# A change to a kernel

A Trainium2 kernel in raw Bass. Each change is traced through the code before it is run; then its result is given, and at the end why.

## The inputs

From the reference program:

~~~python
D_MODEL = 1024
BATCH = 1
SEQ = 512
DEPTH = 2
D_FF = 2816
EPS = 1e-6
ROPE_THETA = 10000.0
Q_BLOCK = 128
N_BRANCH = 3
SB_HEADS = 8
SB_HD = 64
MLA_HEADS = 8
MLA_NOPE = 64
MLA_ROPE = 32
MLA_V = 64
MLA_Q_LORA = 256
MLA_KV_LORA = 128
NSA_HEADS = 8
NSA_GROUPS = 2
NSA_REP = NSA_HEADS // NSA_GROUPS
NSA_HD = 64
CMP_LEN = 32
CMP_STRIDE = 16
CMP_HIDDEN = 128
SLC_LEN = 64
SLC_TOPK = 16
SLC_Q_CHUNK = 64
WIN = 512
FORCE_SCORE = 1e3
NEG_INF = -1e30
SB_W = SB_HEADS * SB_HD
NSA_KV_W = NSA_GROUPS * NSA_HD
IN_SIZES = (SB_W, SB_W, SB_W,
            MLA_Q_LORA, MLA_KV_LORA, MLA_ROPE,
            NSA_HEADS * NSA_HD,
            NSA_KV_W, NSA_KV_W, NSA_KV_W, NSA_KV_W, NSA_KV_W, NSA_KV_W,
            N_BRANCH * NSA_HEADS,
            N_BRANCH * D_MODEL)
N_IN = sum(IN_SIZES)
DEPTH_2 = 1
D_MIX = D_MODEL
GDN_HEADS = 4
GDN_DK = 128
GDN_DV = 128
MLSTM_HEADS = 4
MLSTM_DK = 128
MLSTM_DV = 128
N_DIR = 2
CONV_K = 5
CHUNK = 64
PEER_HEADS = 8
PEER_NKEYS = 128
def setup_inputs(seed=0):
    out = dict(first_inputs(seed))
    for name, value in second_inputs(seed + 1).items():
        if name != "x":
            out[name + "_2"] = value
    return out
def setup_inputs(seed=0):
    import zlib
    import numpy as np
    out = dict(_drawn_inputs(seed))
    spreads = {}
    factors = {'mla_q_norm': 4.257,
     'mla_kv_norm': 3.027,
     'mla_qk_gain_q': 4.301,
     'mla_qk_gain_k': 4.314,
     'nsa_q_gain': 4.6,
     'nsa_k_gain': 4.614,
     'gdn_norm_g_2': 17.104,
     'mlstm_i_bias_2': 31.639,
     'mlstm_norm_g_2': 21.248,
     'norm2_g_2': 9.908,
     'normf_g_2': 7.479}
    for name, (base, spread) in spreads.items():
        noise = np.random.default_rng([zlib.crc32(name.encode()), seed]).standard_normal(out[name].shape)
        drawn = base * np.exp(spread * noise) if base else spread * noise
        out[name] = __import__('jax').numpy.asarray(drawn.astype(out[name].dtype))
    for name, factor in factors.items():
        out[name] = (out[name] * factor).astype(out[name].dtype)
    return out
~~~

## The kernel

This version passes the check below. Parts that the changes do not touch are left out, as marked.

~~~python
from contextlib import ExitStack
import concourse.bass as bass
import numpy as np
from concourse import mybir
F32 = mybir.dt.float32
BF16 = mybir.dt.bfloat16
F32R = mybir.dt.float32r
U32 = mybir.dt.uint32
ALU = mybir.AluOpType
ACT = mybir.ActivationFunctionType
AX = mybir.AxisListType
P = 128
SEQ = 512
TB = SEQ // P
D = 1024
DK = D // P
D_FF = 2816
EPS = 1e-6
# ... lines 19 to 33 left out
    def sem(self, name):
        s = self.taken[0].enter_context(self.nc.semaphore(name))
        self.taken[1].append(s)
        return s
# ... lines 38 to 40 left out
    def next_stage(self):
        self.past[0].close()
        self.past, self.taken = self.taken, (ExitStack(), [])
# ... lines 44 to 47 left out
            def _(sp):
                self.zero_past(sp)
# ... lines 50 to 52 left out
    def link(instruction):
        count[0] += 1
        instruction.then_inc(sem, 1)
        engine.wait_ge(sem, count[0])
# ... lines 57 to 63 left out
    nc.tensor.matmul(out, left[0], right[0], start=start, stop=False)
    nc.tensor.matmul(out, left[0], right[1], start=False, stop=False)
    return nc.tensor.matmul(out, left[1], right[0], start=False, stop=stop)
# ... lines 67 to 88 left out
    nc.vector.tensor_scalar(m.mean, m.bank[:, 0, :], 1.0 / D, EPS, ALU.mult, ALU.add).then_inc(s["mean_ready"], 1)
# ... lines 90 to 102 left out
    def __init__(self, m, gain, chunks, hi, lo, to=None):
# ... lines 104 to 159 left out
    nc.vector.tensor_scalar(m.root, m.bank[:, 7, :], 1.0 / D, EPS, ALU.mult, ALU.add).then_inc(s["mean_ready"], 1)
# ... lines 161 to 165 left out
        tokens, to = slice(t * P, (t + 1) * P), m.bank[:, 6, t:t + 1]
        nc.tensor.matmul(to, m.square_sum[:, tokens], m.ones[:, 0:1], start=True, stop=False)
        last = nc.tensor.matmul(to, m.squares[1][:, tokens], m.ones[:, 0:1], start=False, stop=True)
# ... lines 169 to 174 left out
    nc.vector.tensor_scalar(m.rate_tok, m.bank[:, 6, 0:TB], 1.0 / D, EPS, ALU.mult, ALU.add).then_inc(s["mean_ready"], 1)
# ... lines 176 to 180 left out
def ffn(core, m, name, entry, leaving, wi_dram, wo_dram):
    nc = core.nc
    FK = D_FF // P
# ... lines 184 to 193 left out
    product = hidden[:, FK * SEQ:].rearrange("p (k t) -> p k t", k=FK)
# ... lines 195 to 204 left out
    s, left = enter_steps(core, name), leave_steps(core, name)
    up_loaded, up_hi_ready, up_ready, a_done, a_scaled, b_done, b_scaled, silu_done, product_ready, hidden_hi_ready, hidden_ready = (
        [core.sem(f"{name}_{n}{i}") for i in range(UP)] for n in (
            "up_loaded", "up_hi_ready", "up_ready", "a_done", "a_scaled", "b_done", "b_scaled", "silu_done", "product_ready",
            "hidden_hi_ready", "hidden_ready"))
# ... lines 210 to 369 left out
HEADS, HD, GROUPS = 8, 64, 2
HW = HEADS * HD
Q_LORA, KV_LORA, ROPE = 256, 128, 32
QK_MLA = HD + ROPE
KV_W = GROUPS * HD
BRANCHES = 3
# ... lines 376 to 386 left out
N_CMP = (SEQ - CMP_LEN) // CMP_STRIDE + 1
# ... lines 388 to 404 left out
    qk_loaded, qk_hi_ready, qk_ready, qk_done, qk_copied = (
        [core.sem(f"{n}{i}") for i in range(QK_SLOTS)] for n in ("qk_loaded", "qk_hi_ready", "qk_ready", "qk_done", "qk_copied"))
# ... lines 407 to 548 left out
def per_head(ap, width):
    return ap.rearrange("p (h one) -> p h one", one=1).broadcast_to([ap.shape[0], ap.shape[1], width])
def mla_prepare(core, m, uq_dram, ukv_dram, norm_dram, gain_dram):
    nc = core.nc
    NQ, NKV = HEADS * QK_MLA, HEADS * 2 * HD
# ... lines 554 to 558 left out
    q_tok, k_tok = ([place[:, i * NQ:(i + 1) * NQ] for place in places] for i in range(2))
    key_scales = [m.small[:, 240 + 8 * i:248 + 8 * i] for i in range(2)]
    turn = m.z[:, 7168 - 1024:7168 - 1024 + 4 * HEADS * ROPE].rearrange("p (n h c) -> p n h c", n=4, h=HEADS)
    squares = m.square.rearrange("p a b -> p (a b)")
# ... lines 563 to 567 left out
    squared, root_in, rooted = core.sem("mla_squared"), core.sem("mla_root_in"), core.sem("mla_rooted")
    latent_ready, turned, latent_copied = (core.sem(f"mla_latent_{n}") for n in ("ready", "turned", "copied"))
# ... lines 570 to 577 left out
        def _(sp):
            sp.dma_start(gains, norm_dram.rearrange("a p c -> (a p) c")).then_inc(loaded, 16)
            sp.dma_start(head_gain, gain_dram.rearrange("a p c -> (a p) c")).then_inc(loaded, 16)
            sp.dma_start(m.w[:, 8192:8192 + 2 * NQ], uq_dram.rearrange("a p c -> (a p) c")).then_inc(weights_loaded, 16)
            sp.dma_start(w_ukv, ukv_dram.rearrange("a p c -> (a p) c")).then_inc(weights_loaded, 16)
            core.zero_past(sp)
# ... lines 584 to 697 left out
        def _(pool):
            link = chained(pool, pool_chain)
            pool.wait_ge(loaded, 32)
            for t in range(TB):
                k = k_tok[t % 2].rearrange("p (h c) -> p h c", h=HEADS)
                pool.wait_ge(key_scale, t + 1)
                link(nc.gpsimd.tensor_tensor(k, k, per_head(key_scales[t % 2], QK_MLA), ALU.mult))
                link(nc.gpsimd.tensor_tensor(k, k, spread(head_gain[:, QK_MLA:], HEADS), ALU.mult))
                rotate(nc.gpsimd, link, k, t, turn[:, 2:4]).then_inc(k_ready, 1)
                pool.wait_ge(k_ready, t + 1)
def attention(core, m, name, q_of, branches, mask, out, stick=False, extra=None, fetched=None, input_gain=None):
# ... lines 709 to 715 left out
    SBANK, TBANK, OBANK = 0, 4, 6
# ... lines 717 to 719 left out
    pv_done, o_copied, chain, x_hi_ready, first_loaded = (
        core.sem(f"{name}_{n}") for n in ("pv_done", "o_copied", "chain", "x_hi_ready", "first_loaded"))
# ... lines 722 to 730 left out
        def _(sp):
            if fetched is not None:
                sp.dma_start(*fetched).then_inc(first_loaded, 16)
            core.zero_past(sp)
            if fetched is not None:
                sp.wait_ge(first_loaded, 16)
# ... lines 737 to 749 left out
            def turn(n):
                b = units[n][0]
                pe.wait_ge(ready, 2 * (n + 1))
                if n >= 1:
                    pe.wait_ge(p_copied_act, n)
                    pe.wait_ge(p_copied_dve, n)
                for e in range(2):
                    for kb in range(b + 1):
                        last = nc.tensor.transpose(m.bank[:, TBANK + e, kb * P:(kb + 1) * P], probs[:, n % RING, e, kb * P:(kb + 1) * P],
                                                   m.ident[:])
                    last.then_inc(p_turned, 1)
# ... lines 761 to 874 left out
            def _(pool):
                for n in range(UNITS):
                    keys = keys_at(n)
                    slot = n % RING
                    for e in range(2):
                        pool.wait_ge(max_done, 2 * n + e + 1)
                        if n >= RING:
                            pool.wait_ge(p_turned, 2 * (n - RING) + e + 1)
                        nc.gpsimd.tensor_tensor(probs[:, slot, e, 0:keys], m.odds[:, slot, e, 0:keys], m.left[:, slot, e, 1:keys + 1],
                                                ALU.mult).then_inc(ready, 1)
# ... lines 885 to 919 left out
def nsa_prepare(core, m, w1_dram, small_dram, gain_dram):
# ... lines 921 to 925 left out
    KH = 2 * GROUPS
    q_tok = m.z[:, 0:HW]
    k_tok = m.z[:, 512:512 + KH * HD]
# ... lines 929 to 937 left out
    squares = m.square.rearrange("p a b -> p (a b)")
# ... lines 939 to 944 left out
    squared, summed, mean_ready, rooted, scales_ready = (
        core.sem(f"nsa_{n}") for n in ("squared", "summed", "mean_ready", "rooted", "scales_ready"))
    q_ready, k_ready, turned, copied = (core.sem(f"nsa_{n}") for n in ("q_ready", "k_ready", "turned", "copied"))
    cmp_turned, windows_ready, hidden_done, hidden_ready, cmp_done = (
        core.sem(f"nsa_cmp_{n}") for n in ("turned", "windows_ready", "hidden_done", "hidden_ready", "done"))
# ... lines 950 to 955 left out
        def _(sp):
            sp.dma_start(m.nsa_small[:], small_dram.rearrange("a p c -> (a p) c")).then_inc(small_loaded, 16)
            sp.dma_start(m.w[:, 0:2 * HID], w1_dram.rearrange("a p c -> (a p) c")).then_inc(w1_loaded, 16)
            core.zero_past(sp)
# ... lines 960 to 1122 left out
    turned, copied, scaled, chain = (core.sem(f"cmp_{n}") for n in ("turned", "copied", "scaled", "chain"))
    with nc.Block() as block:
        @block.sync
        def _(sp):
            core.zero_past(sp)
# ... lines 1128 to 1146 left out
        def _(act):
            act.wait_ge(less_max, 1)
            nc.scalar.activation(m.z[:, 0:2 * WIDE], m.z[:, 0:2 * WIDE], ACT.Exp).then_inc(exp_done, 1)
            for b in range(TB):
                for e in range(2):
                    act.wait_ge(turned, 2 * b + e + 1)
                    i = (b * 2 + e) * HH
                    nc.scalar.copy(turned_p[:, i:i + HH, :], m.bank[0:N_CMP, 2 * (b % 2) + e, :]
                                   .rearrange("p (h t) -> p h t", h=HH)).then_inc(copied, 1)
# ... lines 1156 to 1183 left out
def merge(core, m, gain, leaving, gate_dram, out_dram):
# ... lines 1185 to 1205 left out
    left = leave_steps(core, "merge")
# ... lines 1207 to 1213 left out
    first_hi, first_ready, o_hi_ready, o_ready, y_made, y_hi_ready, y_ready, chain = (
        core.sem(f"merge_{n}") for n in ("first_hi", "first_ready", "o_hi_ready", "o_ready", "y_made", "y_hi_ready", "y_ready",
                                         "chain"))
    def raw_slot(u):
        return (u + 1) % RAW
    with nc.Block() as block:
# ... lines 1220 to 1331 left out
        def _(dve):
# ... lines 1333 to 1341 left out
            def gated(n, b):
# ... lines 1343 to 1407 left out
    m.left = m.w[:, 6144:6144 + 6 * (SEQ + 1)].rearrange("p (n e k) -> p n e k", n=3, e=2)
# ... lines 1409 to 1464 left out
    m.scratch = core.sbuf("scratch", [P, 2048])
    m.square = m.scratch[:, 0:2 * SEQ].rearrange("p (n t) -> p n t", n=2)
    m.root = m.scratch[:, 2 * SEQ:3 * SEQ]
    m.square_sum = m.scratch[:, 0:SEQ]
    m.squares = [m.root, m.scratch[:, SEQ:2 * SEQ]]
    m.mean = m.scratch[:, 3 * SEQ:4 * SEQ]
    m.gain = core.sbuf("gain", [P, DK])
    m.ones = core.sbuf("ones", [P, P])
    m.small = core.sbuf("small", [P, 256])
# ... lines 1474 to 1481 left out
    m.ident, m.causal, m.strict = c["ident"], c["causal"], c["strict"]
# ... lines 1483 to 1490 left out
    m.bank = core.ctx.enter_context(nc.psum_tensor("bank", [P, 8, SEQ], F32))
# ... lines 1492 to 1495 left out
    left = leave_steps(core, "start")
    with nc.Block() as block:
        @block.sync
        def _(sp):
            for c in range(DK):
                sp.dma_start(m.x[:, c, :], a["x"][:, c, :]).then_inc(x_loaded[c], 16)
                if c == 0:
                    for l in range(LAYERS):
                        for n, name in enumerate(("ffn1_norm", "mix_norm", "ffn2_norm")):
                            sp.dma_start(m.gains[:, 3 * l + n, :], a[name][l]).then_inc(gains_loaded, 16)
                    sp.dma_start(m.gains[:, 3 * LAYERS, :], a["norm1_2"]).then_inc(gains_loaded, 16)
            leave_sync(sp, leaving, left)
            sp.dma_start(m.const[:], a["const"]).then_inc(const_loaded, 16)
        @block.scalar
        def _(act):
            act.wait_ge(gains_loaded, 16 * (3 * LAYERS + 1))
            leave_scalar(nc, act, m, leaving, left)
        @block.vector
        def _(dve):
            nc.vector.memset(m.ones[:], 1.0)
            dve.wait_ge(gains_loaded, 16 * (3 * LAYERS + 1))
            def update(c):
                dve.wait_ge(x_loaded[c], 16)
                dve.sem_inc(left["x_ready"], 1)
            leave_vector(nc, dve, m, leaving, left, update)
            dve.wait_ge(const_loaded, 16)
            nc.vector.tensor_copy(m.ident_bf[:], m.ident)
            nc.vector.tensor_scalar(m.ident_neg[:], m.ident, -1.0, None, ALU.mult)
            nc.vector.tensor_copy(m.causal_bf[:], m.causal)
            nc.vector.tensor_copy(m.strict_bf[:], m.strict)
def lay_out_first(i):
    f = lambda n: np.asarray(i[n])
    L = LAYERS
# ... lines 1529 to 1538 left out
    gates = w_in[:, :, n_tok:].reshape(L, DK, P, BRANCHES, DK, P).transpose(0, 4, 3, 2, 1, 5).reshape(L, DK, BRANCHES, P, -1)
# ... lines 1540 to 1565 left out
GH = 4
CONV_K = 5
N_FM = 28
FM_AT = dict(gq=0, gk=4, gv=8, gz=12, mo=16, mq=20, mk=24)
KINDS = dict(a=0, b=1, i=2, f=3)
GATE_ROWS = 36
BACK = 32
DIRS = 2
GATE_C = len(KINDS) * GATE_ROWS
def gate_row(d, h):
    return d * BACK + h
def second_projection(core, m, a, entry):
# ... lines 1578 to 1587 left out
    loaded, hi_ready, ready, done, copied = (
# ... lines 1589 to 1593 left out
    with nc.Block() as block:
# ... lines 1595 to 1609 left out
        def _(pe):
# ... lines 1611 to 1628 left out
            for u in range(V_UNITS):
                i = u % SLOTS
                pe.wait_ge(ready[i], rounds + u // SLOTS)
                for j in range(2):
                    k = 2 * u + j
                    part = slice(j * SEQ, (j + 1) * SEQ)
                    for t in range(TB):
                        tokens = slice(t * P, (t + 1) * P)
# ... lines 1637 to 1640 left out
            for t in range(TB):
                tokens = slice(t * P, (t + 1) * P)
# ... lines 1643 to 1698 left out
def gate_rows(core, m):
# ... lines 1700 to 1703 left out
    ones = m.scratch[0:GATE_ROWS, 2 * SEQ:3 * SEQ]
    less = m.scratch[0:GATE_ROWS, 3 * SEQ:4 * SEQ]
    dt_bias, a_log, i_bias, f_bias = (m.gdn_small[0:GATE_ROWS, i:i + 1] for i in range(4))
    turned, biased, rate, soft_done = (core.sem(f"rows_{n}") for n in ("turned", "biased", "rate", "soft_done"))
    act_chain, chain, ready, back, selected = (core.sem(f"rows_{n}") for n in ("act_chain", "chain", "ready", "back", "selected"))
# ... lines 1709 to 1711 left out
        def _(sp):
            core.zero_past(sp)
        @block.tensor
        def _(pe):
            for bank, kind in enumerate(("a", "i", "f")):
                for t in range(TB):
                    last = nc.tensor.transpose(m.bank[0:GATE_ROWS, bank, t * P:(t + 1) * P],
                                               m.gates[:, t, KINDS[kind] * GATE_ROWS:(KINDS[kind] + 1) * GATE_ROWS], m.ident)
                last.then_inc(turned, 1)
            pe.wait_ge(ready, 3)
            for kind, src in enumerate((G, shift, xf)):
                for t in range(TB):
                    last = nc.tensor.transpose(m.bank[:, 3 + kind, t * GATE_ROWS:(t + 1) * GATE_ROWS],
                                               src[:, t * P:(t + 1) * P], m.ident[0:GATE_ROWS, 0:GATE_ROWS])
            last.then_inc(back, 1)
        @block.scalar
        def _(act):
            link = chained(act, act_chain)
            for i, x in enumerate((xa, xf)):
                act.wait_ge(biased, i + 1)
                link(nc.scalar.activation(soft[i], x, ACT.Abs))
                link(nc.scalar.activation(soft[i], soft[i], ACT.Exp, scale=-1.0))
                nc.scalar.activation(soft[i], soft[i], ACT.Ln, bias=1.0).then_inc(soft_done, 1)
            nc.scalar.activation(m.rate[0:GATE_ROWS, :], a_log, ACT.Exp).then_inc(rate, 1)
            nc.scalar.activation(m.beta, m.gates[:, :, GATE_ROWS:2 * GATE_ROWS], ACT.Sigmoid)
# ... lines 1737 to 1775 left out
def mlstm(core, m):
# ... lines 1777 to 1783 left out
    spread_done, score_done, decay_done, weighed, read_m = (
        core.sem(f"ml_{n}") for n in ("spread_done", "score_done", "decay_done", "weighed", "read_m"))
    pv_done, out_read, least_done, convolved, chain = (
        core.sem(f"ml_{n}") for n in ("pv_done", "out_read", "least_done", "convolved", "chain"))
    units = [(h, d) for h in range(GH) for d in range(DIRS)]
    MBANK, SBANK, OBANK = 0, 2, 4
    def queries(d, sb):
        return slice(sb * P, SEQ) if d == 0 else slice(0, (sb + 1) * P)
    with nc.Block() as block:
        @block.sync
        def _(sp):
            core.zero_past(sp)
        @block.tensor
        def _(pe):
# ... lines 1798 to 1811 left out
            for n, (h, d) in enumerate(units):
# ... lines 1813 to 1822 left out
                for sb in range(TB):
# ... lines 1824 to 1827 left out
                    nc.tensor.matmul(m.bank[:, SBANK + i % 2, q], m.fm[:, FM_AT["mk"] + h, sb * P:(sb + 1) * P],
                                     m.fm[:, FM_AT["mq"] + h, q], start=True, stop=True).then_inc(score_done, 1)
# ... lines 1830 to 1833 left out
        def _(act):
            nc.scalar.activation(least, m.bm_tok, ACT.Exp, scale=-1.0).then_inc(least_done, 1)
            for n, (h, d) in enumerate(units):
                act.wait_ge(spread_done, n + 1)
# ... lines 1838 to 1849 left out
        def _(dve):
            link = chained(dve, chain)
            dve.wait_ge(least_done, 1)
            def divide(n):
                h, d = units[n]
                for pair in range(2):
# ... lines 1856 to 1863 left out
                    to = out if d == 0 else part
                    nc.vector.tensor_tensor(to, bank[:, :, 0:P], per_head(x, P), ALU.mult).then_inc(out_read, 1)
# ... lines 1866 to 1883 left out
class OutWeights:
    SLOTS = 4
    def __init__(self, m):
# ... lines 1887 to 1889 left out
        order = [(k + GH) % DK for k in range(DK)]
        self.order = order
# ... lines 1892 to 1896 left out
def gated_norm(core, m, name, at_chunk, func, gain, coming=None):
    nc = core.nc
    sums = m.small[:, 0:TB * GH].rearrange("p (t h) -> p t h", t=TB)
    squares = m.w[:, 0:TB * SEQ].rearrange("p (t c) -> p t c", t=TB)
    gates = m.w[:, 2048:2048 + GH * SEQ].rearrange("p (h t) -> p h t", h=GH)
    squared, mean_ready, rooted, scaled = (core.sem(f"{name}_{n}") for n in ("squared", "mean_ready", "rooted", "scaled"))
    gated, turned, chain = (core.sem(f"{name}_{n}") for n in ("gated", "turned", "chain"))
# ... lines 1904 to 1907 left out
    with nc.Block() as block:
        @block.sync
        def _(sp):
            if coming is not None:
                for k in range(OutWeights.SLOTS):
                    sp.dma_start(w.raw[w.slot(k)], coming[w.order[k]]).then_inc(out_loaded[k], 16)
            core.zero_past(sp)
            if coming is not None:
                for k in range(OutWeights.SLOTS):
                    sp.wait_ge(out_loaded[k], 16)
        @block.scalar
        def _(act):
            nc.scalar.activation(squares, m.o_tok, ACT.Square).then_inc(squared, 1)
            if coming is not None:
                for k in range(EARLY):
                    nc.scalar.copy(w.y_hi[k], w.y[k]).then_inc(y_hi, 1)
            act.wait_ge(mean_ready, 1)
            nc.scalar.activation(sums, sums, ACT.Sqrt).then_inc(rooted, 1)
            nc.scalar.activation(gates, m.fm[:, at_chunk:at_chunk + GH, :], func).then_inc(gated, 1)
            if coming is not None:
                for k in range(EARLY):
                    act.wait_ge(out_loaded[k], 16)
                    nc.scalar.copy(w.hi[w.slot(k)], w.raw[w.slot(k)]).then_inc(out_hi, 1)
        @block.vector
        def _(dve):
            link = chained(dve, chain)
            dve.wait_ge(squared, 1)
            link(nc.vector.tensor_reduce(sums, squares.rearrange("p t (h c) -> p t h c", h=GH), AX.X, ALU.add))
            nc.vector.tensor_scalar(sums, sums, 1.0 / P, EPS, ALU.mult, ALU.add).then_inc(mean_ready, 1)
            dve.wait_ge(rooted, 1)
            link(nc.vector.reciprocal(sums, sums))
            for t in range(TB):
                o = m.o_tok[:, t, :].rearrange("p (h c) -> p h c", h=GH)
                nc.vector.tensor_tensor(o, o, per_head(sums[:, t, :], P), ALU.mult).then_inc(scaled, 1)
# ... lines 1942 to 1945 left out
            dve.wait_ge(gated, 1)
            for h in range(GH):
                dve.wait_ge(turned, h + 1)
                nc.vector.scalar_tensor_tensor(m.fm[:, at_chunk + h, :], m.bank[:, h, :], gain(h), gates[:, h, :], ALU.mult,
# ... lines 1950 to 1955 left out
        def _(pe):
            pe.wait_ge(scaled, TB)
            for h in range(GH):
                for t in range(TB):
                    last = nc.tensor.transpose(m.bank[:, h, t * P:(t + 1) * P], m.o_tok[:, t, h * P:(h + 1) * P], m.ident)
                last.then_inc(turned, 1)
CONV_CHUNKS = 3 * GH
def convolve(nc, dve, m, done, i):
    mid = CONV_K // 2
    taps = m.gdn_small[:, 16:16 + CONV_CHUNKS * CONV_K].rearrange("p (c j) -> p c j", c=CONV_CHUNKS)
    place, c = divmod(i, CONV_CHUNKS)
    if place == 0:
        nc.vector.tensor_scalar(m.cv[:, c, :], m.fm[:, c, :], taps[:, c, mid:mid + 1], None, ALU.mult).then_inc(done, 1)
        return
    j = [j for j in range(CONV_K) if j != mid][place - 1]
    to = slice(max(0, mid - j), SEQ - max(0, j - mid))
    of = slice(max(0, j - mid), SEQ - max(0, mid - j))
    dve.wait_ge(done, i - CONV_CHUNKS + 1)
    nc.vector.scalar_tensor_tensor(m.cv[:, c, to], m.fm[:, c, of], taps[:, c, j:j + 1], m.cv[:, c, to], ALU.mult, ALU.add)\
        .then_inc(done, 1)
# ... lines 1976 to 2067 stand in the diff
    PAIR = 2
    LANES = PAIR * DIRS
    ROUNDS = TB // PAIR
    dir_of = lambda s: s % DIRS
    def block_of(r, s):
        i = r * PAIR + s // DIRS
        return i if dir_of(s) == 0 else TB - 1 - i
    names = ("E", "N", "D", "Dt", "D2", "D2t", "D4", "Z")
    room = [m.w[:, i * LANES * W:(i + 1) * LANES * W] for i in range(6)] + [m.arena[:, 20480:20480 + LANES * W], m.scratch[:]]
    buf = [{n: place[:, s * W:(s + 1) * W] for n, place in zip(names, room)} for s in range(LANES)]
    for lane in buf:
        lane["X"], lane["D8"], lane["D4t"] = lane["E"], lane["Dt"], lane["D2t"]
    def result(r, s):
        return m.inverse[:, dir_of(s) * TB + block_of(r, s), :]
    select = m.select.rearrange("p (r c) -> p r c", c=P)
    heads = lambda x: x.rearrange("p (h c) -> p h c", h=GH)
# ... lines 2084 to 2088 left out
    with nc.Block() as block:
        @block.sync
        def _(sp):
            core.zero_past(sp)
        steps = ["exponents", "turned_qk", "turned_D", "D2", "D2t", "D4", "D4t", "D8", "Y1", "Y2", "Y3"]
        for b_ in (16, 32, 64):
            steps += [f"X{b_}", f"Z{b_}", f"J{b_}"]
        at_step = {n: i for i, n in enumerate(steps)}
# ... lines 2097 to 2112 left out
        def _(pe):
            def operand(name, d, b):
                return result(b, d) if name == "Y" else buf[d][name]
            def product(n, d, b, left, right, needs):
                for x in needs:
                    wait_read(pe, x, d, b)
                last_user = steps[at_step[n] - BANKS] if at_step[n] >= BANKS else None
                if last_user:
                    wait_read(pe, last_user, d, b)
                to = heads(m.bank[:, bank(n, d), :])
                for h in range(GH):
                    last = nc.tensor.matmul(to[:, h, :], heads(operand(left, d, b))[:, h, :], heads(operand(right, d, b))[:, h, :],
                                            start=True, stop=True)
                last.then_inc(pe_done[d], 1)
            def turn(n, d, b, src, needs):
                for x in needs:
                    wait_read(pe, x, d, b)
                last_user = steps[at_step[n] - BANKS] if at_step[n] >= BANKS else None
                if last_user:
                    wait_read(pe, last_user, d, b)
                for h in range(GH):
                    last = nc.tensor.transpose(m.bank[:, bank(n, d), h * P:(h + 1) * P], heads(src)[:, h, :], m.ident)
                last.then_inc(pe_done[d], 1)
            for b in range(ROUNDS):
                for d in range(LANES):
# ... lines 2138 to 2142 left out
                    for h in range(GH):
                        to = m.bank[:, bank("exponents", d), h * P:(h + 1) * P]
# ... lines 2145 to 2170 left out
        def _(act):
            for b in range(ROUNDS):
# ... lines 2173 to 2183 left out
                for n, to in (("turned_qk", None), ("D2", "D2"), ("D4", "D4"), ("D8", "D8"), ("X16", "X"), ("Z16", "Z"),
                              ("X32", "X"), ("Z32", "Z"), ("X64", "X"), ("Z64", "Z")):
                    for d in range(LANES):
                        wait_made(act, n, d, b)
                        dst = m.qk_t[:, dir_of(d) * TB + block_of(b, d), :] if to is None else buf[d][to]
                        nc.scalar.copy(dst, m.bank[:, bank(n, d), :]).then_inc(act_done[d], 1)
        @block.vector
        def _(dve):
# ... lines 2192 to 2194 left out
            ident = spread(m.ident, GH)
            for b in range(ROUNDS):
                for d in range(LANES):
# ... lines 2198 to 2200 left out
                    nc.vector.tensor_tensor(w["Z"], m.qk[:, t, :], w["E"], ALU.mult).then_inc(masked, 1)
                    link[d](nc.vector.tensor_tensor(w["N"], m.kk[:, t, :], w["E"], ALU.mult))
                    beta = m.beta[:, t, dir_of(d) * BACK:dir_of(d) * BACK + GH]
                    link[d](nc.vector.tensor_tensor(heads(w["N"]), heads(w["N"]), per_head(beta, P), ALU.mult))
                    link[d](nc.vector.tensor_scalar(w["N"], w["N"], -1.0, None, ALU.mult))
                    nc.vector.tensor_tensor(heads(w["D"]), heads(w["N"]), mask[d][16], ALU.mult).then_inc(masked, 1)
# ... lines 2207 to 2237 left out
def delta_rule(core, m):
    nc = core.nc
    W = GH * P
    heads = lambda x: x.rearrange("p (h c) -> p h c", h=GH)
# ... lines 2242 to 2249 left out
    left = m.w[:, 18 * W + GW:18 * W + 2 * GW].rearrange("p (t r) -> p t r", t=TB)
# ... lines 2251 to 2263 left out
    with nc.Block() as block:
        @block.sync
        def _(sp):
            core.zero_past(sp)
        @block.tensor
        def _(pe):
# ... lines 2270 to 2274 left out
            for i in range(TB):
                for d in range(DIRS):
                    t = lane(i, d)
                    tokens = slice(t * P, (t + 1) * P)
# ... lines 2279 to 2307 left out
        def _(act):
            act.wait_ge(exponents, 1)
            nc.scalar.activation(left, left, ACT.Exp).then_inc(factors, 1)
            nc.scalar.activation(grown, grown, ACT.Exp).then_inc(factors, 1)
            nc.scalar.activation(whole, whole, ACT.Exp).then_inc(factors, 1)
            for i in range(TB):
                for d in range(DIRS):
                    act.wait_ge(new_done[d], i + 1)
                    if i >= 1:
                        act.wait_ge(out_done[d], i)
                    nc.scalar.copy(new[d], m.bank[:, 4 * d, :]).then_inc(new_ready[d], 1)
        @block.gpsimd
        def _(pool):
            pool.wait_ge(factors, 1)
            for i in range(TB):
                for d in range(DIRS):
                    t = lane(i, d)
                    nc.gpsimd.tensor_tensor(heads(k_dec[:, d * TB + t, :]), heads(m.k_tok[:, t, :]),
                                            per_head(rows_of(left[:, t, :], d), P), ALU.mult).then_inc(decayed, 1)
# ... lines 2327 to 2369 left out
def out_projection(core, m, w_dram, gain_dram, leaving):
# ... lines 2371 to 2375 left out
    y_hi_ready, y_ready, done, plain_ready = (core.sem(f"out2_{n}") for n in ("y_hi_ready", "y_ready", "done", "plain_ready"))
    gain_loaded = core.sem("out2_gain_loaded")
    left = leave_steps(core, "out2")
    def use(k):
        return k // SLOTS + (1 if k % SLOTS >= EARLY else 0)
    with nc.Block() as block:
        @block.sync
        def _(sp):
            sp.dma_start(m.gain[:], gain_dram).then_inc(gain_loaded, 16)
            for k in range(SLOTS, DK):
                i = w.slot(k)
                if use(k - SLOTS) >= 1:
                    sp.wait_ge(ready[i], use(k - SLOTS))
                sp.dma_start(w.raw[i], w_dram[w.order[k]]).then_inc(loaded[i], 16)
            leave_sync(sp, leaving, left)
            core.zero_past(sp)
        @block.tensor
        def _(pe):
            def product(k, c):
                i, cols = w.slot(k), slice(c * P, (c + 1) * P)
                return split_product(nc, m.bank[:, c, :], (w.hi[i][:, cols], w.lo[i][:, cols]), (w.y_hi[k], w.y_lo[k]), start=k == 0,
                                     stop=k == DK - 1)
# ... lines 2398 to 2414 left out
        def _(act):
            for k in range(EARLY, DK):
                i = w.slot(k)
                nc.scalar.copy(w.y_hi[k], w.y[k]).then_inc(y_hi_ready, 1)
                if k >= SLOTS:
                    act.wait_ge(loaded[i], 16)
                    act.wait_ge(used[i], 1)
                nc.scalar.copy(w.hi[i], w.raw[i]).then_inc(hi_ready[i], 1)
            act.wait_ge(gain_loaded, 16)
            leave_scalar(nc, act, m, leaving, left)
# ... lines 2425 to 2438 left out
        def _(pool):
            pool.wait_ge(gain_loaded, 16)
            for c in range(DK):
                pool.wait_ge(left["x_ready"], c + 1)
                nc.gpsimd.tensor_scalar(m.h[:, c, :], m.x[:, c, :], leaving.gain[:, c:c + 1], None, ALU.mult).then_inc(plain_ready, 1)
PH, KEYS, TOP = 8, 128, 16
# ... lines 2445 to 2448 left out
SLOTS_EACH = 8
def choice_steps(core, m, dve, name):
# ... lines 2451 to 2455 left out
    values, left = taken(512, 256), taken(768, 256)
# ... lines 2457 to 2463 left out
        def step(instruction, carried=False):
# ... lines 2465 to 2485 left out
    def choose_head(t, h, per, past):
        step, count = steps(h, per, past)
        square = lambda x: x.rearrange("p (k j) -> p k j", k=TOP)
# ... lines 2489 to 2507 left out
def expert_queries(core, m, a, entry):
# ... lines 2509 to 2516 left out
    loaded, hi_ready, ready, done, copied, scored, kept = (
# ... lines 2518 to 2520 left out
    HEADS = SLOTS // 2
# ... lines 2522 to 2658 left out
def experts(core, m, a, out):
# ... lines 2660 to 2662 left out
    N = SLOTS_EACH
# ... lines 2664 to 2671 left out
    junk, squares, result = (m.w[:, (N + i) * D:(N + i + 1) * D] for i in range(3))
# ... lines 2673 to 2682 left out
    granted, staged_u, staged_v, turned, acts_ready, exp_done, gelu_done, index_ready, weighted = (
        core.sem(f"experts_{n}") for n in ("granted", "staged_u", "staged_v", "turned", "acts_ready", "exp_done", "gelu_done",
                                            "index_ready", "weighted"))
    rows_done, squared, mean_ready, rooted, total_ready, result_ready, stored, chain, choice = (
# ... lines 2687 to 2695 left out
    with nc.Block() as block:
# ... lines 2697 to 2802 left out
        def _(dve):
# ... lines 2804 to 2812 left out
            square = lambda x: x.rearrange("p (k j) -> p k j", k=TOP)
# ... lines 2814 to 2875 left out
            def dot_rows(t, r, meanwhile):
# ... lines 2877 to 2890 left out
                dve.wait_ge(used_u[N - 1], use(t, r, 1) + 1)
# ... lines 2892 to 2899 left out
            def weigh(t):
                gates = m.picked[:, t, :].rearrange("p (h k) -> p h k", h=PH)
# ... lines 2902 to 2908 left out
            def finish(t):
# ... lines 2910 to 2916 left out
                dve.wait_ge(squared, t + 1)
                v.tensor_scalar(sums, sums, 1.0 / D, EPS, ALU.mult, ALU.add).then_inc(mean_ready, 1)
                dve.wait_ge(rooted, t + 1)
# ... lines 2920 to 2925 left out
            for p in range(LAST + 1):
                if p < TB:
                    dve.wait_ge(turned, p + 1)
# ... lines 2929 to 2943 left out
        def _(sp):
            core.zero_past(sp)
            for t in range(TB):
                sp.wait_ge(result_ready, t + 1)
                sp.dma_start(out[t * P:(t + 1) * P, :], result).then_inc(stored, 16)
            sp.wait_ge(stored, 16 * TB)
def second_block(core, m, a, out, to_second):
    m.fm = m.arena[:, 0:N_FM * SEQ].rearrange("p (c t) -> p c t", c=N_FM)
    m.cv = m.arena[:, 14336:14336 + 12 * SEQ].rearrange("p (c t) -> p c t", c=12)
    m.mv = m.arena[:, 20480:20480 + TB * GH * (P + 1)].rearrange("p (t h c) -> p t h c", t=TB, h=GH)
    m.gates = m.arena[:, 22544:22544 + TB * GATE_C].rearrange("p (t c) -> p t c", t=TB)
    m.rows = m.arena[0:GATE_ROWS, 23120:23120 + 6 * SEQ]
    m.select = m.rows[:, 2 * SEQ:4 * SEQ]
    m.o_tok = m.scratch.rearrange("p (t c) -> p t c", t=TB)
    m.k_tok, m.v_tok, m.kk = (m.arena[:, i * 2048:(i + 1) * 2048].rearrange("p (t c) -> p t c", t=TB) for i in range(3))
    m.qk = m.arena[:, 14336 + 8 * SEQ:14336 + 12 * SEQ].rearrange("p (t c) -> p t c", t=TB)
# ... lines 2960 to 2963 left out
    m.rate = m.tail[:, 576:577]
    m.gdn_small = m.tail[:, 580:580 + 96]
# ... lines 2966 to 2968 left out
    m.queries = m.arena[:, 14592:14592 + 4 * SEQ].rearrange("p (n t) -> p n t", n=4)
    m.keys = m.arena[:, 8192:8192 + PAIRS * KEYS]
    m.final_gain = m.arena[:, 10240:10240 + D]
    m.picked = m.arena[:, 11264:11264 + TB * PICKS].rearrange("p (t c) -> p t c", t=TB)
    m.index = m.arena[:, 11776:11776 + TB * PICKS].bitcast(U32).rearrange("p (t c) -> p t c", t=TB)
    m.acts = m.arena[:, 12288:12288 + PICKS]
    m.iota = m.arena[:, 12416:12416 + TOP]
    m.staged = m.arena[:, 12432:12432 + 2 * RING].bitcast(U32)
    m.dots = m.arena[:, 12464:12464 + RING]
    m.choose = m.arena[:, 12800:12800 + 1792]
    m.scores = m.arena[:, 16640:16640 + TB * PAIRS * KEYS].rearrange("p (t c) -> p t c", t=TB)
    second_projection(core, m, a, to_second)
    core.next_stage()
    gate_rows(core, m)
# ... lines 2983 to 2990 stand in the diff
    core.next_stage()
    delta_rule(core, m)
    core.next_stage()
    gated_norm(core, m, "gdn_norm", FM_AT["gz"], ACT.Silu, lambda h: m.gdn_small[:, 76:77], coming=a["w_out_2"])
    core.next_stage()
    to_queries = Entry(m, m.gain, [a["peer_wq_2"][j] for j in range(2)], (18432, 20480), (19456, 21504),
                       to=([c * SEQ for c in range(DK)], [4096 + c * SEQ for c in range(4)] + [24832 + c * SEQ for c in range(3)] + [6144]))
    out_projection(core, m, a["w_out_2"], a["norm2_2"], to_queries)
    core.next_stage()
    expert_queries(core, m, a, to_queries)
    core.next_stage()
    experts(core, m, a, out)
    core.zero_all()
def lay_out_second(i):
# ... lines 3005 to 3010 left out
    names = ("gq", "gk", "gv", "gz", "a", "b", "mq", "mk", "mv", "mo", "i", "f")
# ... lines 3012 to 3014 left out
    gates = np.zeros((D, GATE_C), w_in.dtype)
    small = np.zeros((P, 96), w_in.dtype)
    for kind, at_ in KINDS.items():
        for d in range(DIRS):
            gates[:, at_ * GATE_ROWS + d * BACK:][:, :GH] = part[kind][:, d * GH:(d + 1) * GH]
    for n, name in enumerate(("gdn_dt_bias_2", "gdn_a_log_2", "mlstm_i_bias_2", "mlstm_f_bias_2")):
        for d in range(DIRS):
            small[d * BACK:d * BACK + GH, n] = f(name)[d]
# ... lines 3023 to 3052 left out
        core, m = Core(nc, ctx), Memory()
# ... lines 3054 to 3068 left out
~~~

## The check

Each version is built for the chip and then run in the instruction-level simulator with its race detector on. The run must end, and the outputs must be finite and agree with the reference within bounds. A version can fail by a data race, a semaphore race, a deadlock, NaN or inf, wrong values, a read of memory that it has not written, or a refusal by the build. The simulator fills memory that was never written with NaN and refuses most reads of bytes that still belong to an earlier tile.

## Change 1, to the kernel above

~~~diff
--- before.py
+++ after.py
@@ -1976,92 +1976,141 @@
 def conv_and_turn(core, m):
     nc = core.nc
     N = 3 * GH
-    silu_done, squared, summed, mean_ready, rooted = (
-        core.sem(f"conv_{n}") for n in ("silu_done", "squared", "summed", "mean_ready", "rooted"))
-    unit, turned, turned_read, products_done, products_read, chain = (
-        core.sem(f"conv_{n}") for n in ("unit", "turned", "turned_read", "products_done", "products_read", "chain"))
-    square = m.scratch.rearrange("p (n t) -> p n t", n=4)[:, 0:2]
-    root = m.scratch.rearrange("p (n t) -> p n t", n=4)[:, 2:4]
+    AT_GATE = FM_AT["mo"]
     order = [*range(GH, 2 * GH), *range(GH)]
-    blocks = [("v", t) for t in range(TB)] + [("k", t) for t in range(TB)]
-    after = [(0,), (1,), (2,), (3,), (), (4,), (5,), (6, 7)]
+    silus = [*range(GH, 2 * GH), *range(GH), *range(2 * GH, 3 * GH)]
+    heads = lambda x: x.rearrange("p (h c) -> p h c", h=GH)
+    o_squares = m.w[:, 0:TB * SEQ]
+    gates = m.w[:, 2048:2048 + GH * SEQ].rearrange("p (h t) -> p h t", h=GH)
+    square = m.w[:, 4096:4096 + 2 * TB * SEQ].rearrange("p (n c) -> p n c", n=2 * TB)
+    o_rate = m.small[:, 0:TB * GH].rearrange("p (t h) -> p t h", t=TB)
+    rate = m.small[:, TB * GH:3 * TB * GH]
+    rates = m.small[:, 0:3 * TB * GH]
+    by_block = rate.rearrange("p (n t) -> p t n", t=TB)
+    silu_done, o_squared, squared, mean_ready, rooted, rate_ready = (
+        core.sem(f"conv_{n}") for n in ("silu_done", "o_squared", "squared", "mean_ready", "rooted", "rate_ready"))
+    k_turned, q_turned, v_turned, o_turned, k_read, v_read, o_read, spread_done = (
+        core.sem(f"conv_{n}") for n in ("k_turned", "q_turned", "v_turned", "o_turned", "k_read", "v_read", "o_read", "spread_done"))
+    scaled, gated, unit, kk_done, qk_done, chain = (
+        core.sem(f"conv_{n}") for n in ("scaled", "gated", "unit", "kk_done", "qk_done", "chain"))
+    LOW, HIGH = 0, TB
     with nc.Block() as block:
         @block.sync
         def _(sp):
             core.zero_past(sp)
+        @block.gpsimd
+        def _(pool):
+            nc.gpsimd.tensor_tensor(o_squares, m.scratch[:], m.scratch[:], ALU.mult).then_inc(o_squared, 1)
+            pool.wait_ge(rate_ready, 1)
+            for t in range(TB):
+                pool.wait_ge(k_read, t + 1)
+                nc.gpsimd.tensor_tensor(heads(m.k_tok[:, t, :]), heads(m.k_tok[:, t, :]), per_head(by_block[:, t, 0:GH], P), ALU.mult)
+        @block.scalar
+        def _(act):
+            for c in silus:
+                nc.scalar.activation(m.cv[:, c, :], m.cv[:, c, :], ACT.Silu).then_inc(silu_done, 1)
+            for t in range(TB):
+                act.wait_ge(k_turned, t + 1)
+                nc.scalar.activation(square[:, t, :], m.bank[:, LOW + t, :], ACT.Square).then_inc(squared, 1)
+            for t in range(TB):
+                act.wait_ge(q_turned, t + 1)
+                nc.scalar.activation(square[:, TB + t, :], m.bank[:, HIGH + t, :], ACT.Square).then_inc(squared, 1)
+            act.wait_ge(mean_ready, 1)
+            nc.scalar.activation(rates, rates, ACT.Sqrt).then_inc(rooted, 1)
+            for t in range(TB):
+                act.wait_ge(v_turned, t + 1)
+                nc.scalar.copy(m.v_tok[:, t, :], m.bank[:, LOW + t, :]).then_inc(v_read, 1)
+            for h in range(GH):
+                nc.scalar.activation(gates[:, h, :], m.fm[:, AT_GATE + h, :], ACT.Sigmoid).then_inc(gated, 1)
+            for t in range(TB):
+                act.wait_ge(kk_done, t + 1)
+                nc.scalar.copy(m.kk[:, t, :], m.bank[:, LOW + t, :])
         @block.vector
         def _(dve):
             link = chained(dve, chain)
-            def mean(n):
-                dve.wait_ge(summed, n + 1)
-                nc.vector.tensor_scalar(root[:, n % 2, :], m.bank[:, n % 2, :], EPS, None, ALU.add).then_inc(mean_ready, 1)
-            mean(0)
-            for n, c in enumerate(order):
-                if n + 1 < 2 * GH:
-                    if n >= 1:
-                        dve.wait_ge(unit, n)
-                    mean(n + 1)
-                dve.wait_ge(rooted, n + 1)
-                link(nc.vector.reciprocal(root[:, n % 2, :], root[:, n % 2, :]))
+            dve.wait_ge(o_squared, 1)
+            link(nc.vector.tensor_reduce(o_rate, o_squares.rearrange("p (t h c) -> p t h c", t=TB, h=GH), AX.X, ALU.add))
+            link(nc.vector.tensor_scalar(o_rate, o_rate, 1.0 / P, EPS, ALU.mult, ALU.add))
+            for t in range(TB):
+                dve.wait_ge(squared, t + 1)
+                nc.vector.tensor_copy(m.k_tok[:, t, :], m.bank[:, LOW + t, :]).then_inc(k_read, 1)
+                last = nc.vector.tensor_reduce(by_block[:, t, 0:GH], heads(square[:, t, :]), AX.X, ALU.add)
+            for t in range(TB):
+                dve.wait_ge(squared, TB + t + 1)
+                last = nc.vector.tensor_reduce(by_block[:, t, GH:2 * GH], heads(square[:, TB + t, :]), AX.X, ALU.add)
+            link(last)
+            nc.vector.tensor_scalar(rate, rate, EPS, None, ALU.add).then_inc(mean_ready, 1)
+            dve.wait_ge(rooted, 1)
+            nc.vector.reciprocal(rates, rates).then_inc(rate_ready, 1)
+            dve.wait_ge(rate_ready, 1)
+            for t in range(TB):
+                o = heads(m.o_tok[:, t, :])
+                nc.vector.tensor_tensor(o, o, per_head(o_rate[:, t, :], P), ALU.mult).then_inc(scaled, 1)
+            def normalise(n):
+                c = order[n]
+                dve.wait_ge(spread_done, n + 1)
                 scale = P ** -0.5 if c < GH else 1.0
-                nc.vector.scalar_tensor_tensor(m.cv[:, c, :], m.cv[:, c, :], scale, root[:, n % 2, :], ALU.mult, ALU.mult)\
+                nc.vector.scalar_tensor_tensor(m.cv[:, c, :], m.cv[:, c, :], scale, m.bank[:, HIGH + n % GH, :], ALU.mult, ALU.mult)\
                     .then_inc(unit, 1)
+            for n in range(GH):
+                normalise(n)
+            for h in range(GH):
+                dve.wait_ge(gated, h + 1)
+                dve.wait_ge(o_turned, h + 1)
+                nc.vector.scalar_tensor_tensor(m.fm[:, AT_GATE + h, :], m.bank[:, LOW + h, :], m.gdn_small[:, 77 + h:78 + h],
+                                               gates[:, h, :], ALU.mult, ALU.mult).then_inc(o_read, 1)
+            for n in range(GH, 2 * GH):
+                normalise(n)
             for t in range(TB):
-                dve.wait_ge(products_done, TB + t + 1)
-                nc.vector.tensor_copy(m.qk[:, t, :], m.bank[:, 4 + t, :])
-        @block.scalar
-        def _(act):
-            for c in range(N):
-                nc.scalar.activation(m.cv[:, c, :], m.cv[:, c, :], ACT.Silu).then_inc(silu_done, 1)
-            act.wait_ge(silu_done, 2 * GH)
-            def squares(n):
-                if n >= 2:
-                    act.wait_ge(summed, n - 1)
-                nc.scalar.activation(square[:, n % 2, :], m.cv[:, order[n], :], ACT.Square).then_inc(squared, 1)
-            squares(0)
-            for n in range(2 * GH):
-                if n + 1 < 2 * GH:
-                    squares(n + 1)
-                act.wait_ge(mean_ready, n + 1)
-                nc.scalar.activation(root[:, n % 2, :], root[:, n % 2, :], ACT.Sqrt).then_inc(rooted, 1)
-                for i in after[n]:
-                    what, t = blocks[i]
-                    act.wait_ge(turned, i + 1)
-                    to = m.k_tok if what == "k" else m.v_tok
-                    nc.scalar.copy(to[:, t, :], m.bank[:, 2 + i % 2, :]).then_inc(turned_read, 1)
-            for t in range(TB):
-                act.wait_ge(products_done, t + 1)
-                nc.scalar.copy(m.kk[:, t, :], m.bank[:, 4 + t, :]).then_inc(products_read, 1)
+                dve.wait_ge(qk_done, t + 1)
+                nc.vector.tensor_copy(m.qk[:, t, :], m.bank[:, HIGH + t, :])
         @block.tensor
         def _(pe):
-            for n in range(2 * GH):
-                pe.wait_ge(squared, n + 1)
-                if n >= 2:
-                    pe.wait_ge(mean_ready, n - 1)
-                nc.tensor.matmul(m.bank[:, n % 2, :], m.ones[:], square[:, n % 2, :], start=True, stop=True).then_inc(summed, 1)
-                for i in after[n]:
-                    what, t = blocks[i]
-                    if what == "v":
-                        pe.wait_ge(silu_done, N)
-                    else:
-                        pe.wait_ge(unit, GH)
-                    if i >= 2:
-                        pe.wait_ge(turned_read, i - 1)
-                    for h in range(GH):
-                        c = GH + h if what == "k" else 2 * GH + h
-                        last = nc.tensor.transpose(m.bank[:, 2 + i % 2, h * P:(h + 1) * P], m.cv[:, c, t * P:(t + 1) * P], m.ident)
-                    last.then_inc(turned, 1)
-            for left in (GH, 0):
-                if left == 0:
-                    pe.wait_ge(unit, 2 * GH)
+            def turn(to, at_chunk, t, done):
+                for h in range(GH):
+                    last = nc.tensor.transpose(m.bank[:, to + t, h * P:(h + 1) * P], m.cv[:, at_chunk + h, t * P:(t + 1) * P], m.ident)
+                last.then_inc(done, 1)
+            def spread_rate(n):
                 for t in range(TB):
-                    tokens = slice(t * P, (t + 1) * P)
-                    if left == 0:
-                        pe.wait_ge(products_read, t + 1)
-                    for h in range(GH):
-                        last = nc.tensor.matmul(m.bank[:, 4 + t, h * P:(h + 1) * P], m.cv[:, left + h, tokens],
-                                                m.cv[:, GH + h, tokens], start=True, stop=True)
-                    last.then_inc(products_done, 1)
+                    last = nc.tensor.matmul(m.bank[:, HIGH + n % GH, t * P:(t + 1) * P],
+                                            rate[:, n * TB + t:n * TB + t + 1].broadcast_to([P, P]), m.ident, start=True, stop=True)
+                last.then_inc(spread_done, 1)
+            def product(to, t, left, done):
+                tokens = slice(t * P, (t + 1) * P)
+                for h in range(GH):
+                    last = nc.tensor.matmul(m.bank[:, to + t, h * P:(h + 1) * P], m.cv[:, left + h, tokens],
+                                            m.cv[:, GH + h, tokens], start=True, stop=True)
+                last.then_inc(done, 1)
+            pe.wait_ge(silu_done, GH)
+            for t in range(TB):
+                turn(LOW, GH, t, k_turned)
+            pe.wait_ge(silu_done, 2 * GH)
+            for t in range(TB):
+                turn(HIGH, 0, t, q_turned)
+            pe.wait_ge(silu_done, N)
+            for t in range(TB):
+                pe.wait_ge(squared, t + 1)
+                pe.wait_ge(k_read, t + 1)
+                turn(LOW, 2 * GH, t, v_turned)
+            pe.wait_ge(rate_ready, 1)
+            pe.wait_ge(squared, 2 * TB)
+            for n in range(GH):
+                spread_rate(n)
+            pe.wait_ge(scaled, TB)
+            for h in range(GH):
+                pe.wait_ge(v_read, h + 1)
+                for t in range(TB):
+                    last = nc.tensor.transpose(m.bank[:, LOW + h, t * P:(t + 1) * P], m.o_tok[:, t, h * P:(h + 1) * P], m.ident)
+                last.then_inc(o_turned, 1)
+            for n in range(GH, 2 * GH):
+                pe.wait_ge(unit, n - GH + 1)
+                spread_rate(n)
+            for t in range(TB):
+                pe.wait_ge(o_read, t + 1)
+                product(LOW, t, GH, kk_done)
+            pe.wait_ge(unit, 2 * GH)
+            for t in range(TB):
+                product(HIGH, t, 0, qk_done)
 def delta_inverse(core, m):
     nc = core.nc
     W = GH * P
@@ -2983,8 +3032,6 @@
     core.next_stage()
     mlstm(core, m)
     core.next_stage()
-    gated_norm(core, m, "ml_norm", FM_AT["mo"], ACT.Sigmoid, lambda h: m.gdn_small[:, 77 + h:78 + h])
-    core.next_stage()
     conv_and_turn(core, m)
     core.next_stage()
     delta_inverse(core, m)
~~~

### Trace

1. The diff, hunk by hunk.
 - Names in `conv_and_turn`: `square`/`root` in scratch go. `o_squares` is m.w 0:2048, `gates` m.w 2048:4096, `square` m.w 4096:8192. `o_rate` is m.small 0:16, `rate` 16:48, `rates` 0:48. There are 20 semaphores in place of 11.
 - Pool block (new): squares scratch, later scales `m.k_tok` in place.
 - ACT: Silu in order k, q, v; Squares from banks 0..3 and 4..7; Sqrt; v copies; Sigmoid gates; kk copies.
 - DVE: reductions, k copies, reciprocal, o scaling, eight `normalise`, four gated products, qk copies.
 - PE: k, q, v and o transposes, `spread_rate`, kk and qk products. LOW is banks 0..3, HIGH is 4..7.
 - `second_block`: the `ml_norm` call and one `next_stage` go.

2. Room and aliases. `delta_inverse` uses m.w up to 6*4*512 = 12288, so 8192 is inside the tensor, and m.small is 256 wide against 48. In the arena, `k_tok` is 0:2048, `v_tok` 2048:4096 and `kk` 4096:6144, which are fm chunks 0..11. The gate chunks 12..15 start at 6144 and `mo` chunks 16..19 cover 8192:10240, so no output lands on them. Chunks 0..11 are read by `convolve`, which takes semaphore `done` and is driven from the mlstm stage (`convolved` is one of its names), hence before this block. `m.qk` is 14336+4096 onward, the same bytes as cv chunks 8..11 (v). Does a qk copy destroy v too early? It waits `qk_done`, issued by PE after every v transpose, and the skill page on TensorE states that matmuls start and complete in program order. Closed.

3. Does m.w or m.small carry live data across this stage? `delta_inverse` starts by filling `room` in m.w, and `delta_rule` takes further pieces there as its own work area. The old norm overwrote m.w 0:4096 and m.small 0:16. For the wider m.small 16:48, no later use is printed: `sums` in `gated_norm` is 0:16, written before being read. The per-token arrays are defined in lines 2960 to 2963, left out; the neighbouring `m.rate = m.tail[:, 576:577]` leaves 576 = 4*144 columns in `m.tail` in front of it, but those lines are not printed.

4. Start of the block. Pool writes `o_squares = scratch*scratch`; all of scratch is `o_tok`, produced by mlstm. DVE waits `o_squared` 1, reduces [P,4,4,128] to [P,4,4] and links, then scales by 1/128 plus EPS and links. Scratch is written only later, by the `scaled` loop, on DVE after that wait, so the Pool read is ordered. All of `o_rate` is written before use.

5. Banks LOW, first trip t=0. PE waits `silu_done` 4; `silus` begins with chunks 4..7, so these are the k chunks that `turn(LOW, GH, ...)` reads. ACT waits `k_turned` 1, squares bank 0, `squared` = 1. DVE waits `squared` 1 and only then copies bank 0: ACT and DVE do not share the bank at once. PE's v transpose into bank 0 waits `squared` 1 and `k_read` 1. Middle t=2 waits 3 and 3; last t=3 waits 4 and 4. Then ACT copies v, `v_read` h+1 gates the o transpose into bank h, DVE reads it after `o_turned` h+1, and `o_read` t+1 gates the kk product. Each handover has its wait.

6. Banks HIGH. q transposes wait `silu_done` 8 (chunks 0..3 are done by then). ACT squares bank 4+t and raises `squared` to 5..8. DVE's second loop waits 5..8 and reduces from SBUF, not PSUM. PE's spreads n=0..3 wait `rate_ready` 1 and `squared` 8 before overwriting banks 4..7. DVE reads bank 4+n%4 after `spread_done` n+1. Spread n=4 waits `unit` 1, n=7 waits `unit` 4. qk products wait `unit` 8. No collision.

7. Is `start=True` on four column parts of one bank a fault? Each clears written bits of the bank, not data, and nothing accumulates afterwards; every 128-column part is complete alone. Closed by the PSUM rules of the Trainium skill.

8. Rate layout. `by_block` maps (t, n) to column n*4+t. k block t writes n=0..3, q block t writes n=4..7; all 32 columns are written. `spread_rate(n)` reads column n*4+t as a [P,P] stationary operand with every column equal, moving operand identity: out[m, j] = rate[j]. Token j's rate thus lies on every partition at column t*128+j, the layout of cv. `order[0]` is chunk 4, k head 0, matching n=0; `order[4]` is chunk 0, matching q head 0. Operands are SBUF, the output is PSUM, N = 128. A zero step in the free dimension of the stationary operand is only a step value; the Trainium skill's limits on column step concern fast weight load, which is off for fp32.

9. The DVE reductions: seven of the eight lack increments, and only the last is linked. `tensor_scalar(rate, ...)` reads all 32 columns. `link(last)` increments on the eighth and waits; VectorE's queue is strict FIFO and the next operation starts only after the pipe empties, so the earlier seven are finished by the eighth's completion. ACT's Sqrt waits `mean_ready` 1 and covers `o_rate` as well, which was linked earlier. Reciprocal waits `rooted`, and its own increment is waited by DVE, PE and Pool before reading. Single-valued semaphores, each with one producer engine, so no semaphore race.

10. Pool's in-place scaling. At t it waits `k_read` t+1 and `rate_ready`; operands are all SBUF, the strided [P,4] expanded by `per_head` to [P,4,128]. No core reads another core's partitions. `k_tok` has no further access in this block. Scaling after transposing gives the same values as transposing the normalised k, since the factor is per token and head.

11. In-place normalising against the transposes. DVE writes cv chunk 4 after `spread_done` 1, which PE raises after all k, q and v transposes. kk reads normalised k: PE has waited `unit` 4 at n=7. qk reads normalised q after `unit` 8. Scale for c < 4 is P**-0.5, as before.

12. Gated product. ACT writes `gates[:, h, :]` from `fm` chunk 16+h, `gated` h+1; DVE overwrites that chunk after the same wait. One PSUM input, one SBUF input, a [P,1] scalar from `gdn_small` column 77+h ≤ 80. For `normalise` also only one PSUM tensor input.

13. A cycle of waits? ACT: Silus, Squares, then `mean_ready` (DVE, needs only Squares and Pool). DVE: `rooted`, scaling, normalise 0..3 (PE needs `rate_ready`), then `gated` and `o_turned`. PE at the o transposes needs `scaled` 4, issued before normalise, and `v_read`, which ACT issues after `rooted`. PE at n=4 needs `unit` 1, already issued; kk needs `o_read`, issued on DVE ahead of normalise 4..7; those need spreads 4..7, which stand before kk on PE. No cycle.

14. Stage bookkeeping. With one stage removed, mlstm's semaphores are the past set while conv runs and `core.zero_past(sp)` remains in conv. The twenty new names are distinct. The `mo` result is finished before `gdn_norm` reads `w.y`.

15. No fault was found. The riskiest new access is the reuse of banks LOW by k, v, o and kk in turn, closed by `pe.wait_ge(k_read, t + 1)`, `pe.wait_ge(v_read, h + 1)` and `pe.wait_ge(o_read, t + 1)`. What remains open is the unprinted placement lines of step 3 and the builder's acceptance of the broadcast stationary operand. The forecast is a pass.

Verdict before the run: it passes the check (chance of passing: 86 in 100).

### Result

The version passed the check. It also gave the right result on a Trainium2 chip.

## Why change 1 passed

A near version failed with a data race:

~~~text
PsumBankConflict: PSUM bank conflict (core 0): DVE READ(bank) and the earlier Activation READ(bank) both use PSUM bank 0, partitions 0-31, and nothing orders them: the earlier instruction is Activation instruction #1445 and engine DVE is only synchronized with Activation instructions through #1436.
Prior Instruction I-17394 : ACT Activation wait:S[conv_k_turned]>=1 out=[dt.float32@weights_set+4096:[[12288, 128], [1, 512]]] in=[dt.float32@bank_set:[[4096, 128], [1, 512]], 0, 1, 0] func=ActivationFunctionType.Square  update:S[conv_squared]++1
[cut]
~~~

From that version to this one:

~~~diff
--- before.py
+++ after.py
@@ -2033,7 +2033,6 @@
             link(nc.vector.tensor_scalar(o_rate, o_rate, 1.0 / P, EPS, ALU.mult, ALU.add))
             for t in range(TB):
-                dve.wait_ge(k_turned, t + 1)
+                dve.wait_ge(squared, t + 1)
                 nc.vector.tensor_copy(m.k_tok[:, t, :], m.bank[:, LOW + t, :]).then_inc(k_read, 1)
-                dve.wait_ge(squared, t + 1)
                 last = nc.vector.tensor_reduce(by_block[:, t, 0:GH], heads(square[:, t, :]), AX.X, ALU.add)
             for t in range(TB):
~~~

The easiest place to break is bank LOW + t just after `turn(LOW, GH, t, k_turned)`, because two engines read it. ACT squares `m.bank[:, LOW + t, :]` after `act.wait_ge(k_turned, t + 1)`, and DVE copies the same bank into `m.k_tok[:, t, :]`. In this version `dve.wait_ge(squared, t + 1)` stands in front of the copy. `squared` is incremented by the Square itself, so the Square has finished reading bank t before DVE starts.

The near version had `dve.wait_ge(k_turned, t + 1)` there, with the `squared` wait only after the copy. One transpose group then released both readers. The message names an Activation read and a DVE read of bank 0, partitions 0-31, and prints the Square waiting on `conv_k_turned`. DVE was synchronized with Activation only through #1436, while the Square is #1445. The message does not print the DVE instruction; it is likely the `tensor_copy` at t = 0.

The deciding rule is the PSUM page's, and the message agrees: two engines on one bank and quadrant collide, a ScalarE read against a VectorE read included. The later holders of LOW are kept apart by `k_read`, `squared`, `v_turned`, `v_read`, `o_turned`, `o_read` and `kk_done`. The near version on a chip: not run.

The trace in hindsight. Step 5 decided it: "DVE waits `squared` 1 and only then copies bank 0: ACT and DVE do not share the bank at once." That is the very order the near version lacked: there the `squared` wait stood after the copy. Step 15 named the PE waits on LOW as the closing lines instead, though step 5 had the ACT and DVE pair.

Step 9 is false in "the next operation starts only after the pipe empties": the VectorE page says a next op that is not held starts earlier, and that the DRAIN is no visibility fence. The wait after the eighth reduction, through `link(last)`, is what the code relies on.

Step 3 rested on left-out placement lines, and step 14's reader of `w.y` on unprinted code. The pass settles both for this kernel, and also the build's acceptance of the broadcast stationary operand.

To carry over. When a rewrite lets ScalarE and VectorE both read one PSUM bank and quadrant after the same matmul or transpose, check that one reader is ordered after the other's completion, by a wait on its semaphore or through another engine that has waited for it, and not only after the producer's; the PSUM page counts read against read as a collision.
